# A change to a kernel

A Trainium2 kernel in Tile for eight cores. Each change is traced through the code before it is run; then its result is given, and at the end why.

## The inputs

From the reference program:

~~~python
D_MODEL = 1024
BATCH = 1
SEQ = 256
DEPTH = 1
CONV_DIM = 512
CONV_WIDTH = 31
CONV_GROUPS = 8
N_HEADS = 8
HEAD_DIM = 64
ATTN_DIM = N_HEADS * HEAD_DIM
Q_BLOCK = 128
N_EXPERTS = 64
TOP_K = 8
N_GROUPS = 8
TOPK_GROUPS = 4
EXPERT_DIM = 256
SHARED_DIM = 256
ROUTED_SCALE = 2.5
TOKEN_CHUNK_MAX = 1024
EPS = 1e-6
OFF_CONV = 0
OFF_Q = OFF_CONV + 2 * CONV_DIM
OFF_K = OFF_Q + ATTN_DIM
OFF_V = OFF_K + ATTN_DIM
OFF_F = OFF_V + ATTN_DIM
OFF_GC = OFF_F + N_HEADS
OFF_GA = OFF_GC + D_MODEL
IN_COLS = OFF_GA + D_MODEL
kernel_name = "hybrid_conformer_fox_moe_block"
_drawn_inputs = setup_float32
def setup_float32(seed: int = 0) -> dict:
    key = jax.random.key(0)
    ks = jax.random.split(key, 24)
    L, D = DEPTH, D_MODEL
    f32 = jnp.float32
    def nrm(k, shape, scale):
        return jax.random.normal(k, shape, f32) * scale
    return {
        "x": nrm(ks[0], (BATCH, SEQ, D), 1.0),
        "c": nrm(ks[1], (BATCH, D), 1.0),
        "w_ada": nrm(ks[2], (L, D, 6 * D), 0.1 * D ** -0.5),
        "b_ada": nrm(ks[3], (L, 6 * D), 0.02),
        "norm1_g": 1.0 + nrm(ks[4], (L, D), 0.02),
        "w_in": nrm(ks[5], (L, D, IN_COLS), D ** -0.5),
        "w_dw": nrm(ks[6], (L, CONV_WIDTH, CONV_DIM), CONV_WIDTH ** -0.5),
        "b_dw": nrm(ks[7], (L, CONV_DIM), 0.02),
        "conv_gn_g": 1.0 + nrm(ks[8], (L, CONV_DIM), 0.02),
        "conv_gn_b": nrm(ks[9], (L, CONV_DIM), 0.02),
        "w_conv_out": nrm(ks[10], (L, CONV_DIM, D), CONV_DIM ** -0.5),
        "q_norm_g": 1.0 + nrm(ks[11], (L, HEAD_DIM), 0.02),
        "k_norm_g": 1.0 + nrm(ks[12], (L, HEAD_DIM), 0.02),
        "b_forget": 2.0 + nrm(ks[13], (L, N_HEADS), 0.1),
        "w_attn_out": nrm(ks[14], (L, ATTN_DIM, D), ATTN_DIM ** -0.5),
        "w_out": nrm(ks[15], (L, D, D), D ** -0.5),
        "norm2_g": 1.0 + nrm(ks[16], (L, D), 0.02),
        "w_router": nrm(ks[17], (L, D, N_EXPERTS), D ** -0.5),
        "router_bias": nrm(ks[18], (L, N_EXPERTS), 0.01),
        "w_experts_gate_up": nrm(ks[19], (L, N_EXPERTS, D, 2 * EXPERT_DIM), D ** -0.5),
        "w_experts_down": nrm(ks[20], (L, N_EXPERTS, EXPERT_DIM, D), EXPERT_DIM ** -0.5),
        "w_shared_gate_up": nrm(ks[21], (L, D, 2 * SHARED_DIM), D ** -0.5),
        "w_shared_down": nrm(ks[22], (L, SHARED_DIM, D), SHARED_DIM ** -0.5),
    }
def setup_float32(seed=0):
    import zlib
    import numpy as np
    out = dict(_drawn_inputs(seed))
    spreads = {}
    factors = {'b_ada': 3.036,
     'norm1_g': 8.0,
     'w_dw': 2.863,
     'b_dw': 8.0,
     'conv_gn_g': 8.0,
     'conv_gn_b': 8.0,
     'q_norm_g': 8.0,
     'k_norm_g': 8.0,
     'b_forget': 8.0,
     'w_attn_out': 3.801,
     'norm2_g': 8.0,
     'router_bias': 6.606}
    for name, (base, spread) in spreads.items():
        noise = np.random.default_rng([zlib.crc32(name.encode()), seed]).standard_normal(out[name].shape)
        drawn = base * np.exp(spread * noise) if base else spread * noise
        out[name] = __import__('jax').numpy.asarray(drawn.astype(out[name].dtype))
    for name, factor in factors.items():
        out[name] = (out[name] * factor).astype(out[name].dtype)
    return out
def setup_inputs():
    return {k: jnp.asarray(v).astype(jnp.bfloat16) for k, v in setup_float32(0).items()}
~~~

## The kernel

This version passes the check below. Parts that the changes do not touch are left out, as marked.

~~~python
from concourse import bass, mybir
FP = mybir.dt.float32
BF = mybir.dt.bfloat16
AF = mybir.ActivationFunctionType
OP = mybir.AluOpType
AX = mybir.AxisListType
D = 1024
T = 256
KT = 8
OFF_Q, OFF_K, OFF_V, OFF_F, OFF_GC, OFF_GA = 1024, 1536, 2048, 2560, 2568, 3592
GROUPS = [list(range(8))]
EPS = 1e-6
def input_shard_spec():
    ax = ("core_a", "core_b", "hbm")
    return {
        "w_ada": (None, None, ax),
        "w_experts_gate_up": (None, ax, None, None),
        "w_experts_down": (None, ax, None, None),
    }
def kernel(tc, ins, outs):
    nc = tc.nc
    V, S, G, PE, SY = nc.vector, nc.scalar, nc.gpsimd, nc.tensor, nc.sync
    out = outs[0]
    pid = nc.partition_id()
    from contextlib import ExitStack
    with ExitStack() as st:
# ... lines 27 to 33 left out
        cvec = cst.tile([8, 128], BF, name="cvec")
        SY.dma_start(out=cvec[:], in_=ins["c"][0, :].rearrange("(r p) -> r p", p=128))
        xin = r1.tile([128, 2, D], BF, name="xin", offset=21536)
        for t in range(2):
            SY.dma_start(out=xin[:, t], in_=ins["x"][0, t * 128 : (t + 1) * 128, :])
        wada = r1.tile([128, KT, 768], BF, name="wada", offset=0)
        adav = ins["w_ada"][0].rearrange("(k p) c -> p k c", p=128)
        for i in range(4):
            SY.dma_start(out=wada[:, 2 * i : 2 * i + 2, :], in_=adav[:, 2 * i : 2 * i + 2, :])
        vec = cst.tile([64, 128], BF, name="vec")
        SY.dma_start(out=vec[0:48, :], in_=ins["b_ada"][0].rearrange("(r p) -> r p", p=128))
        SY.dma_start(out=vec[48:56, :], in_=ins["norm1_g"][0].rearrange("(r p) -> r p", p=128))
        SY.dma_start(out=vec[56:64, :], in_=ins["norm2_g"][0].rearrange("(r p) -> r p", p=128))
        dw = cst.tile([31, 2, 64], BF, name="dw")
        bdw = cst.tile([1, 64], BF, name="bdw")
        gnv = cst.tile([128, 2], BF, name="gnv")
        qkg = cst.tile([64, 2], BF, name="qkg")
        bfg = cst.tile([128, 1], BF, name="bfg")
        for j in range(2):
            SY.dma_start(out=dw[:, j, :], in_=ins["w_dw"][0][:, bass.ds(pid * 64, 64)])
        xown = cst.tile([32, D], BF, name="xown")
        SY.dma_start(out=xown[:], in_=ins["x"][0, bass.ds(pid * 32, 32), :])
        win = r1.tile([128, KT, 577], BF, name="win", offset=12288)
        winv = ins["w_in"][0].rearrange("(k p) c -> p k c", p=128)
        sections = []
        pos = 0
        for off, n in ((OFF_Q, 64), (OFF_K, 64), (OFF_V, 64), (OFF_F, 1), (0, 64), (512, 64), (OFF_GC, 128), (OFF_GA, 128)):
            sections.append((pos, off, n))
            pos += n
        def load_win(i):
            pos, off, n = sections[i]
            SY.dma_start(out=win[:, :, pos : pos + n], in_=winv[:, :, bass.ds(pid * n + off, n)])
        for i in range(2):
            load_win(i)
        modl = xch.tile([128, 6], FP, name="modl")
        moda = xch.tile([128, 8, 6], FP, name="moda")
        gc_s, ga_s = [xch.tile([128, 8, 32], FP, name=f"g{i}_s") for i in "ca"]
        gc_r, ga_r = [xch.tile([128, 8, 32], FP, name=f"g{i}_r") for i in "ca"]
        u_s = xch.tile([128, 8, 64], BF, name="u_s")
        u_r = xch.tile([128, 8, 64], BF, name="u_r")
        o_s = xch.tile([128, 8, 64], BF, name="o_s")
        o_r = xch.tile([128, 8, 64], BF, name="o_r")
        h_s = xch.tile([128, 256], BF, name="h_s")
        h_r = xch.tile([128, 8, 256], BF, name="h_r")
        cw_s = xch.tile([64, 32], BF, name="cw_s")
        cw_r = xch.tile([8, 8, 32], BF, name="cw_r")
        parts = ((0, 4), (4, 6), (6, 8))
        y_r = [xch.tile([128, 8, 32 * (b - a)], BF, name=f"y_r{i}") for i, (a, b) in enumerate(parts)]
        f_s = [xch.tile([32, 128 * (b - a)], BF, name=f"f_s{i}") for i, (a, b) in enumerate(parts)]
        f_all = xch.tile([128, 8, 256], BF, name="f_all")
# ... lines 84 to 91 left out
        def send(i, dst, src, **kw):
            inc = cc.remote_dma_broadcast_einops(dst, src, remote_sem=cc.sems[i], **kw)
            cc.wait_inc(cc.sems[i], inc, acquire=[dst])
        def rsqrt(dst, src, scale, n, pool):
            p = src.shape[0]
            ln = pool.tile([p, n], FP, name="ln", bufs=2)
            S.activation(ln[:], src, AF.Ln, bias=eps[:p], scale=scale)
            S.activation(dst, ln[:], AF.Exp, scale=-0.5)
        w1 = st.enter_context(tc.sbuf_pool(name="w1", bufs=1))
        p1 = st.enter_context(tc.psum_pool(name="p1", bufs=1))
        def ps(shape, dt=FP):
            return p1.tile(shape, dt, name="ps", bufs=8)
        idf = cst.tile([128, 128], FP, name="idf")
        G.memset(idf[:], 0.0)
        G.affine_select(out=idf[:], in_=idf[:], compare_op=OP.not_equal, fill=1.0, base=0, pattern=[[-1, 128]], channel_multiplier=1)
        idb = cst.tile([128, 128], BF, name="idb")
        V.tensor_copy(idb[:], idf[:])
        onf = cst.tile([128, 128], FP, name="onf")
        G.memset(onf[:], 1.0)
        onb = cst.tile([2, 128], BF, name="onb")
        G.memset(onb[:], 1.0)
        eps = cst.tile([128, 1], FP, name="eps")
        G.memset(eps[:], EPS)
        ntri = cst.tile([128, 256], BF, name="ntri")
        G.memset(ntri[:], -1.0)
        G.affine_select(out=ntri[:], in_=ntri[:], compare_op=OP.is_ge, fill=0.0, base=0, pattern=[[1, 256]], channel_multiplier=-1)
        msk = cst.tile([128, 128], BF, name="msk")
        G.memset(msk[:], 0.0)
        G.affine_select(out=msk[:], in_=msk[:], compare_op=OP.is_ge, fill=-1e30, base=0, pattern=[[-1, 128]], channel_multiplier=1)
        us = cst.tile([128, 286], BF, name="us")
        G.memset(us[:, 0:30], 0.0)
        st.enter_context(tc.manual_schedule())
        zz = cst.tile([128, 512], BF, name="zz")
        G.memset(zz[:], 0.0)
        def warm(n):
            w_ = ps([128, 512])
            for _ in range(n):
                PE.matmul(w_[:], lhsT=zz[:, 0:128], rhs=zz[:], start=True, stop=True)
        def gate(ap):
            G.memset(ap, 0.0)
        cps = ps([128, 8], BF)
        PE.transpose(cps[:], cvec[:], idb[:8, :8])
        cT = w1.tile([128, 8], FP, name="cT")
        V.tensor_copy(cT[:], cps[:])
        ec = w1.tile([128, 8], FP, name="ec")
        S.activation(ec[:], cT[:], AF.Exp, scale=-1.0)
        V.tensor_scalar(out=ec[:], in0=ec[:], scalar1=1.0, scalar2=None, op0=OP.add)
        V.reciprocal(ec[:], ec[:])
        sc = w1.tile([128, 8], FP, name="sc")
        V.tensor_tensor(out=sc[:], in0=cT[:], in1=ec[:], op=OP.mult)
        schl = w1.tile([128, 8, 2], BF, name="schl")
        V.tensor_copy(schl[:, :, 0], sc[:])
        V.tensor_tensor(out=schl[:, :, 1], in0=sc[:], in1=schl[:, :, 0], op=OP.subtract)
        ssx = w1.tile([128, 2], FP, name="ssx")
        xnT = r2.tile([128, KT, T], FP, name="xnT", offset=0)
        sqx = r2.tile([128, 2, D], FP, name="sqx", offset=8192)
        xT = [ps([128, 4, T], BF) for _ in range(2)]
        for t in range(2):
            for k in range(KT):
                PE.transpose(xT[k // 4][:, k % 4, t * 128 : (t + 1) * 128], xin[:, t, k * 128 : (k + 1) * 128], idb[:])
        S.activation(sqx[:, 0, :], xin[:, 0, :], AF.Square, accum_out=ssx[:, 0:1])
        V.scalar_tensor_tensor(out=sqx[:, 1, :], in0=xin[:, 1, :], scalar=1.0, in1=xin[:, 1, :], op0=OP.mult, op1=OP.mult, accum_out=ssx[:, 1:2])
        rsx = w1.tile([128, 2], FP, name="rsx")
        rsqrt(rsx[:], ssx[:], 1.0 / D, 2, w1)
        rsxb = w1.tile([128, 2, 128], FP, name="eg")
        V.tensor_copy(rsxb[:], rsx[:].unsqueeze(2).to_broadcast([128, 2, 128]))
        rbp = ps([128, T])
        for t in range(2):
            PE.matmul(rbp[:, t * 128 : (t + 1) * 128], lhsT=rsxb[:, t, :], rhs=idf[:], start=True, stop=True)
        rbs = w1.tile([128, T], FP, name="u32")
        S.copy(rbs[:], rbp[:])
        def normed(k2):
            V.tensor_tensor(out=xnT[:, 2 * k2 : 2 * k2 + 2, :], in0=xT[k2 // 2][:, 2 * (k2 % 2) : 2 * (k2 % 2) + 2, :], in1=rbs[:].unsqueeze(1).to_broadcast([128, 2, T]), op=OP.mult)
        normed(0)
        normed(1)
        mps = ps([128, 6, 2])
        for k in range(KT):
            for i in range(6):
                PE.matmul(mps[:, i, :], lhsT=wada[:, k, i * 128 : (i + 1) * 128], rhs=schl[:, k, :], start=(k == 0 and i == 0), stop=(k == KT - 1), skip_group_check=True)
        vps = ps([128, 64], BF)
        PE.transpose(vps[:], vec[:], idb[:64, :64])
        wtp = ps([128, 31], BF)
        PE.transpose(wtp[:], dw[:].rearrange("p a b -> p (a b)"), idb[:31, :31])
        xo_ps = ps([128, KT, 32], BF)
        for k in range(KT):
            PE.transpose(xo_ps[:, k, :], xown[:, k * 128 : (k + 1) * 128], idb[:32, :32])
        warm(6)
        V.tensor_reduce(out=modl[:], in_=mps[:], axis=AX.X, op=OP.add)
        normed(2)
        normed(3)
        inc = cc.remote_dma_broadcast_einops(moda[:], modl[:], remote_sem=cc.sems[0], repeat="R p f -> S p R f")
        gate(win[0:1, 0, 128:129])
        cc.wait_inc(cc.sems[0], inc, acquire=[moda[:]])
        for i in range(2, 8):
            load_win(i)
        SY.dma_start(out=bfg[:], in_=ins["b_forget"][0:1, bass.ds(pid, 1)].partition_broadcast(128))
        SY.dma_start(out=qkg[:, 0:1], in_=ins["q_norm_g"][0, :].unsqueeze(1))
        SY.dma_start(out=qkg[:, 1:2], in_=ins["k_norm_g"][0, :].unsqueeze(1))
        SY.dma_start(out=bdw[:], in_=ins["b_dw"][:, bass.ds(pid * 64, 64)])
        wc = r3.tile([128, 4, D], BF, name="wc", offset=0)
        SY.dma_start(out=wc[:], in_=ins["w_conv_out"][0].rearrange("(r p) n -> p r n", p=128))
        for h in range(2):
            SY.dma_start(out=gnv[h * 64 : h * 64 + 64, 0:1], in_=ins["conv_gn_g"][0, bass.ds(pid * 64, 64)].unsqueeze(1))
            SY.dma_start(out=gnv[h * 64 : h * 64 + 64, 1:2], in_=ins["conv_gn_b"][0, bass.ds(pid * 64, 64)].unsqueeze(1))
        wa = r3.tile([128, 4, D], BF, name="wa", offset=8192)
        SY.dma_start(out=wa[:], in_=ins["w_attn_out"][0].rearrange("(r p) n -> p r n", p=128))
        wo = r3.tile([128, KT, D], BF, name="wo", offset=16384)
        for i in range(2):
            SY.dma_start(out=wo[:, 4 * i : 4 * i + 4], in_=ins["w_out"][0].rearrange("(k p) n -> p k n", p=128)[:, 4 * i : 4 * i + 4])
        wr = cst.tile([128, KT, 64], BF, name="wr")
        SY.dma_start(out=wr[:], in_=ins["w_router"][0].rearrange("(k p) n -> p k n", p=128))
        rb = cst.tile([32, 64], BF, name="rb")
        SY.dma_start(out=rb[:], in_=ins["router_bias"][0:1, :].partition_broadcast(32))
        wsg = wts.tile([128, KT, 512], BF, name="wsg")
        wsgv = ins["w_shared_gate_up"][0].rearrange("(k p) n -> p k n", p=128)
        wsd = wts.tile([128, 2, D], BF, name="wsd")
        SY.dma_start(out=wsd[:], in_=ins["w_shared_down"][0].rearrange("(k p) n -> p k n", p=128))
        wg, wd = [None] * 8, [None] * 8
        late_g = {5: (r2, 0), 6: (r1, 0), 7: (r1, 8192)}
        late_d = {4: (r2, 12288), 5: (r2, 8192), 6: (r1, 16384), 7: (r1, 20480)}
        def load_expert(e, which, gated=False):
# ... lines 213 to 215 left out
            if e in late:
                a = late[e][0].tile(shape, BF, name=nm, offset=late[e][1])
            else:
                a = wts.tile(shape, BF, name=nm)
            if gated:
                gate(a[0:1, 0, 0:1])
            src = ins[("w_experts_gate_up", "w_experts_down")[which]][0, e]
            SY.dma_start(out=a[:], in_=src.rearrange("(k p) n -> p k n", p=128))
            (wg, wd)[which][e] = a
        vT = cst.tile([128, 64], FP, name="vT")
        V.tensor_copy(vT[:], vps[:])
        wdw = w1.tile([128, 31], FP, name="wdw")
        V.tensor_copy(wdw[:], wtp[:])
        id2 = w1.tile([128, 64], FP, name="id2")
        V.tensor_tensor(out=id2[:], in0=idf[:, 0:64], in1=idf[:, 64:128], op=OP.add)
        dg = w1.tile([128, 32, 64], BF, name="dg")
        xoT = cst.tile([128, KT, 32], FP, name="xoT")
        S.copy(xoT[:], xo_ps[:])
        mod = cst.tile([128, 48], FP, name="mod")
        V.tensor_tensor(out=mod[:], in0=moda[:].rearrange("p r f -> p (r f)"), in1=vT[:, 0:48], op=OP.add)
        a1 = cst.tile([128, 8], FP, name="a1")
        V.scalar_tensor_tensor(out=a1[:], in0=mod[:, 8:16], scalar=1.0, in1=vT[:, 48:56], op0=OP.add, op1=OP.mult)
        shl = w1.tile([128, 8, 2], BF, name="shl")
        V.tensor_copy(shl[:, :, 0], mod[:, 0:8])
        V.tensor_tensor(out=shl[:, :, 1], in0=mod[:, 0:8], in1=shl[:, :, 0], op=OP.subtract)
        swp = ps([2, 193])
        for k in range(KT):
            PE.matmul(swp[:], lhsT=shl[:, k, :], rhs=win[:, k, 0:193], start=(k == 0), stop=(k == KT - 1))
        hh = r2.tile([128, KT, T], BF, name="hh", offset=8192)
        hl = r2.tile([128, KT, T], BF, name="hl", offset=12288)
        for k in range(KT):
            if k in (3, 6):
                G.tensor_scalar(out=hh[:, k, :], in0=xnT[:, k, :], scalar1=a1[:, k : k + 1], scalar2=None, op0=OP.mult)
            else:
                S.mul(hh[:, k, :], xnT[:, k, :], a1[:, k : k + 1])
            V.scalar_tensor_tensor(out=hl[:, k, :], in0=xnT[:, k, :], scalar=a1[:, k : k + 1], in1=hh[:, k, :], op0=OP.mult, op1=OP.subtract)
        sws = w1.tile([2, 2, 193], BF, name="sws")
        S.copy(sws[:, 0, :], swp[:])
        V.tensor_tensor(out=sws[:, 1, :], in0=swp[:], in1=sws[:, 0, :], op=OP.subtract)
        G.tensor_tensor(out=dg[:, 0:31], in0=id2[:].unsqueeze(1).to_broadcast([128, 31, 64]), in1=wdw[:].unsqueeze(2).to_broadcast([128, 31, 64]), op=OP.mult)
        q_ = ps([128, 2, 193])
        def projq(k):
            for t in range(2):
                for j, hx in enumerate((hh, hl)):
                    PE.matmul(q_[:, t, :], lhsT=hx[:, k, t * 128 : (t + 1) * 128], rhs=win[:, k, 0:193], start=(k == 0 and j == 0 and t == 0), stop=False, skip_group_check=True)
        def projT(p_, c0, ks):
            for k in ks:
                for j, hx in enumerate((hh, hl)):
                    PE.matmul(p_[:], lhsT=win[:, k, c0 : c0 + 128], rhs=hx[:, k, :], start=(k == 0 and j == 0), stop=(k == KT - 1 and j == 1))
        ag, gc, ga = ps([128, T]), ps([128, T]), ps([128, T])
        bps = ps([128, 3, 2])
        def bias(i):
            for k in range(KT):
                PE.matmul(bps[:, i, :], lhsT=win[:, k, 193 + 128 * i : 321 + 128 * i], rhs=shl[:, k, :], start=(k == 0), stop=(k == KT - 1))
        for k in range(4):
            projq(k)
        for k in range(4, 8):
            projT(ag, 193, range(k - 4, k - 3))
            projq(k)
        for t in range(2):
            for j in range(2):
                PE.matmul(q_[:, t, :], lhsT=onb[:], rhs=sws[:, j, :], start=False, stop=(j == 1), skip_group_check=True)
        bias(0)
        projT(ag, 193, range(4, 8))
        for i in (1, 2):
            bias(i)
        sqj = w1.tile([128, 2, 128], FP, name="sqj")
        S.activation(sqj[:], q_[:, :, 0:128], AF.Square)
        bf32 = w1.tile([128, 1], FP, name="bf32")
        V.tensor_copy(bf32[:], bfg[:])
        fl = w1.tile([128, 2], FP, name="fl")
        V.tensor_scalar(out=fl[:], in0=q_[:, :, 192], scalar1=bf32[:], scalar2=None, op0=OP.add)
        fa = w1.tile([128, 2], FP, name="fa")
        V.scalar_tensor_tensor(out=fa[:], in0=fl[:], scalar=-1.0, in1=fl[:], op0=OP.mult, op1=OP.min)
        ssq = w1.tile([128, 4], FP, name="ssq")
        V.tensor_reduce(out=ssq[:], in_=sqj[:].rearrange("p t (j d) -> p (t j) d", j=2), axis=AX.X, op=OP.add)
        fe = w1.tile([128, 2], FP, name="fe")
        S.activation(fe[:], fa[:], AF.Exp)
        S.activation(fe[:], fe[:], AF.Ln, bias=onf[:, 0:1])
        rsq = w1.tile([128, 4], FP, name="rsq")
        rsqrt(rsq[:], ssq[:], 1.0 / 64, 4, w1)
        lf = w1.tile([128, 2], FP, name="lf")
        V.scalar_tensor_tensor(out=lf[:], in0=fl[:], scalar=0.0, in1=fe[:], op0=OP.min, op1=OP.subtract)
        qkn = w1.tile([128, 2, 2, 64], FP, name="qkn")
        V.tensor_tensor(out=qkn[:], in0=q_[:, :, 0:128].rearrange("p t (j d) -> p t j d", j=2), in1=rsq[:].rearrange("p (t j) -> p t j", t=2).unsqueeze(3).to_broadcast([128, 2, 2, 64]), op=OP.mult)
        bia3 = w1.tile([128, 3], FP, name="bia3")
        V.tensor_reduce(out=bia3[:], in_=bps[:], axis=AX.X, op=OP.add)
        eg = w1.tile([64, T], FP, name="eg")
        V.tensor_scalar(out=eg[:], in0=ag[64:128, :], scalar1=bia3[64:128, 0:1], scalar2=-40.0, op0=OP.add, op1=OP.max)
        S.activation(eg[:], eg[:], AF.Exp, scale=-1.0)
        lfl = w1.tile([128, 2, 2], BF, name="lfl")
        V.tensor_copy(lfl[:, :, 0], lf[:])
        V.tensor_tensor(out=lfl[:, :, 1], in0=lf[:], in1=lfl[:, :, 0], op=OP.subtract)
        lfb = w1.tile([128, 2, 2, 128], BF, name="lfb")
        G.tensor_copy(lfb[:], lfl[:].unsqueeze(3).to_broadcast([128, 2, 2, 128]))
        gqk = w1.tile([64, 2], FP, name="gqk")
        V.tensor_copy(gqk[:], qkg[:])
        gnf = w1.tile([128, 4], FP, name="gnf")
        V.tensor_copy(gnf[:, 0:2], gnv[:])
        V.tensor_scalar(out=gnf[:, 2:4], in0=gnv[:], scalar1=-1.0, scalar2=None, op0=OP.mult)
        gg = w1.tile([64, 1], FP, name="gg")
        V.scalar_tensor_tensor(out=gg[:], in0=gqk[:, 0:1], scalar=0.125, in1=gqk[:, 1:2], op0=OP.mult, op1=OP.mult)
        projT(gc, 321, range(3))
        qkT = ps([64, 2, T])
        for j in range(2):
            for t in range(2):
                PE.transpose(qkT[:, j, t * 128 : (t + 1) * 128], qkn[:, t, j, :], idf[:])
        projT(gc, 321, range(3, 8))
        qkh = w1.tile([64, 2, T], BF, name="qkh")
        qkl = w1.tile([64, 2, T], BF, name="qkl")
        S.mul(qkh[:, 0, :], qkT[:, 0, :], gg[:])
        S.copy(qkh[:, 1, :], qkT[:, 1, :])
        S.activation(eg[:], eg[:], AF.Ln, bias=onf[:64, 0:1])
        S.activation(eg[:], eg[:], AF.Exp, scale=-1.0)
        V.scalar_tensor_tensor(out=qkl[:, 0, :], in0=qkT[:, 0, :], scalar=gg[:], in1=qkh[:, 0, :], op0=OP.mult, op1=OP.subtract)
        V.tensor_tensor(out=qkl[:, 1, :], in0=qkT[:, 1, :], in1=qkh[:, 1, :], op=OP.subtract)
        u32 = w1.tile([64, T], FP, name="u32")
        V.scalar_tensor_tensor(out=u32[:], in0=ag[0:64, :], scalar=bia3[0:64, 0:1], in1=eg[:], op0=OP.add, op1=OP.mult)
        S.copy(us[0:64, 30:], u32[:])
        V.tensor_tensor(out=us[64:128, 30:], in0=u32[:], in1=us[0:64, 30:], op=OP.subtract)
        vhl = w1.tile([128, 2, 2, 2, 64], BF, name="vhl")
        vb = q_[:, :, 128:192].unsqueeze(2).to_broadcast([128, 2, 2, 64])
        S.copy(vhl[:, :, 0], vb)
        prb = w1.tile([128, 2, T], FP, name="prb")
        mx = w1.tile([128, 2], FP, name="mx")
        sm = w1.tile([128, 2], FP, name="sm")
        ri = w1.tile([128, 2], FP, name="ri")
        ss = [None, None]
        for t in (1, 0):
# ... lines 345 to 352 left out
            for i, (a, b) in enumerate(((qkh, qkh), (qkl, qkh), (qkh, qkl))):
                PE.matmul(s_[:, :n], lhsT=a[:, 0, t * 128 : (t + 1) * 128], rhs=b[:, 1, :n], start=False, stop=(i == 2), skip_group_check=True)
            V.tensor_reduce(out=mx[:, t : t + 1], in_=s_[:, :n], axis=AX.X, op=OP.max, negate=True)
            S.activation(prb[:, t, :n], s_[:, :n], AF.Exp, bias=mx[:, t : t + 1], accum_out=sm[:, t : t + 1])
        mv = w1.tile([128, 2, 2], FP, name="mv")
        rg = w1.tile([128, 2], FP, name="rg")
        cvs = [None, None]
        ey = w1.tile([128, 2, 128], FP, name="ey")
        y32 = w1.tile([128, 2, 128], FP, name="y32")
        def conv(t):
            cv = cvs[t] = ps([128, 64])
            PE.matmul(cv[:], lhsT=onb[0:1, :], rhs=bdw[:], start=True, stop=False)
            for k in range(31):
                PE.matmul(cv[:], lhsT=us[:, t * 128 + k : t * 128 + k + 128], rhs=dg[:, k, :], start=False, stop=(k == 30))
        def norm_stats(t):
            bs = w1.tile([128, 6], FP, name="bs", bufs=2)
            V.bn_stats(out=bs[:], in_=cvs[t][:])
            V.bn_aggr(out=mv[:, t, :], in_=bs[:])
            rsqrt(rg[:, t : t + 1], mv[:, t, 1:2], 1.0, 1, w1)
        def norm_apply(t):
            cn = w1.tile([128, 2, 64], FP, name="cn", bufs=2)
            V.tensor_scalar(out=cn[:], in0=cvs[t][:].unsqueeze(1).to_broadcast([128, 2, 64]), scalar1=mv[:, t, 0:1], scalar2=rg[:, t : t + 1], op0=OP.subtract, op1=OP.mult)
            return cn
        yT = ps([128, 2, 128])
        def turn(t, cn):
            PE.transpose(yT[:, t, :], cn[:].rearrange("p a b -> p (a b)"), idf[:])
        A2A = dict(rearrange="R p S f -> S p R f")
        conv(0)
        V.tensor_tensor(out=vhl[:, :, 1], in0=vb, in1=vhl[:, :, 0], op=OP.subtract)
        V.tensor_scalar(out=gc_s[:], in0=gc[:].rearrange("p (s f) -> p s f", s=8), scalar1=bia3[:, 1:2], scalar2=-40.0, op0=OP.add, op1=OP.max)
        conv(1)
        send(1, gc_r[:], gc_s[:], **A2A)
# ... lines 385 to 396 left out
        pth = w1.tile([128, 3, 128], BF, name="pth")
        ptl = w1.tile([128, 3, 128], BF, name="ptl")
        S.copy(pth[:], ptp[:])
        V.tensor_tensor(out=ptl[:], in0=ptp[:], in1=pth[:], op=OP.subtract)
        projT(ga, 449, range(4))
        turn(1, cn1)
        S.activation(ey[:], yT[:], AF.Exp, bias=gnf[:, 3:4], scale=gnf[:, 2:3])
        V.tensor_scalar(out=y32[:], in0=yT[:], scalar1=gnf[:, 0:1], scalar2=gnf[:, 1:2], op0=OP.mult, op1=OP.add)
        V.tensor_scalar(out=ey[:], in0=ey[:], scalar1=1e18, scalar2=None, op0=OP.min)
        S.activation(ey[:], ey[:], AF.Ln, bias=onf[:, 0:1])
        S.activation(ey[:], ey[:], AF.Exp, scale=-1.0)
        ops_ = ps([128, T])
        for t, blks in ((1, ((1, 0), (2, 1))), (0, ((0, 0),))):
            terms = [(i, t2, a, b) for a, b in ((0, pth), (1, pth), (0, ptl)) for i, t2 in blks]
            for n, (i, t2, a, b) in enumerate(terms):
                PE.matmul(ops_[:, t * 128 : (t + 1) * 128], lhsT=vhl[:, t2, a].rearrange("p a d -> p (a d)"), rhs=b[:, i, :], start=(n == 0), stop=(n == len(terms) - 1))
        projT(ga, 449, range(4, 8))
        ov = ops_[:].rearrange("p (s f) -> p s f", s=8)
        V.tensor_copy(o_s[:, :, 0:32], ov)
        V.tensor_tensor(out=o_s[:, :, 32:64], in0=ov, in1=o_s[:, :, 0:32], op=OP.subtract)
        send(3, o_r[:], o_s[:], **A2A)
        V.tensor_scalar(out=ga_s[:], in0=ga[:].rearrange("p (s f) -> p s f", s=8), scalar1=bia3[:, 2:3], scalar2=-40.0, op0=OP.add, op1=OP.max)
        send(12, ga_r[:], ga_s[:], **A2A)
        V.tensor_tensor(out=y32[:], in0=y32[:], in1=ey[:], op=OP.mult)
        tv = y32[:].rearrange("p t (s f) -> p (t s) f", s=4)
        S.copy(u_s[:, :, 0:32], tv)
        V.tensor_tensor(out=u_s[:, :, 32:64], in0=tv, in1=u_s[:, :, 0:32], op=OP.subtract)
        inc1 = cc.remote_dma_broadcast_einops(u_r[:], u_s[:], remote_sem=cc.sems[2], **A2A)
        gate(wsg[0:1, 0, 0:1])
        SY.dma_start(out=wsg[:], in_=wsgv)
        load_expert(0, 0)
        load_expert(0, 1)
        load_expert(1, 1)
        cc.wait_inc(cc.sems[2], inc1, acquire=[u_r[:]])
        def pairs(src, nm):
            c_ = w1.tile([128, 4, 64], BF, name=nm)
            v_ = src[:].rearrange("p (i j) f -> p i j f", j=2)
            V.tensor_copy(c_[0:64], v_[0:64, :, 0, :])
            V.tensor_copy(c_[64:128], v_[64:128, :, 1, :])
            return c_
        def sigm(src, nm):
            s_ = w1.tile([128, 8, 32], FP, name=nm)
            S.activation(s_[:], src[:], AF.Exp, scale=-1.0)
            S.activation(s_[:], s_[:], AF.Ln, bias=onf[:, 0:1])
            S.activation(s_[:], s_[:], AF.Exp, scale=-1.0)
            return s_
        def yproj(w_, src):
            p_ = [ps([128, 4, 64]) for _ in range(2)]
            for nt in range(8):
                for r in range(4):
                    PE.matmul(p_[nt // 4][:, nt % 4, :], lhsT=w_[:, r, nt * 128 : (nt + 1) * 128], rhs=src[:, r, :], start=(r == 0), stop=(r == 3))
            return p_
        def half(t, h):
            return t[:, 4 * h : 4 * h + 4]
        def fold(dst, p_, h):
            V.tensor_reduce(out=half(dst, h), in_=p_[h][:].rearrange("p k (j t) -> p k t j", j=2), axis=AX.X, op=OP.add)
        def tt(dst, x_, y_, op, h, eng=None):
            (eng or V).tensor_tensor(out=half(dst, h), in0=half(x_, h), in1=half(y_, h), op=op)
        def bk(ap):
            return ap.unsqueeze(2).to_broadcast([128, KT, 32])
        warm(5)
        oc = pairs(o_r, "oc_")
        a2 = cst.tile([128, 8], FP, name="a2")
        V.scalar_tensor_tensor(out=a2[:], in0=mod[:, 32:40], scalar=1.0, in1=vT[:, 56:64], op0=OP.add, op1=OP.mult)
        pa = yproj(wa, oc)
        sgc = sigm(gc_r, "eg")
        uc = pairs(u_r, "uc_")
        pc = yproj(wc, uc)
        sga = sigm(ga_r, "u32")
        ya = w1.tile([128, KT, 32], FP, name="sqj")
        yc = w1.tile([128, KT, 32], FP, name="qkn")
        mg = w1.tile([128, KT, 64], BF, name="qkh")
# ... lines 469 to 472 left out
        tt(ya, ya, sga, OP.mult, 0)
        tt(yc, yc, ya, OP.add, 0)
        fold(yc, pc, 1)
        S.copy(half(mg, 0)[:, :, 0:32], half(yc, 0))
        tt(yc, yc, sgc, OP.mult, 1)
        tt(ya, ya, sga, OP.mult, 1)
        V.tensor_tensor(out=half(mg, 0)[:, :, 32:64], in0=half(yc, 0), in1=half(mg, 0)[:, :, 0:32], op=OP.subtract)
        tt(yc, yc, ya, OP.add, 1)
        S.copy(half(mg, 1)[:, :, 0:32], half(yc, 1))
        V.tensor_tensor(out=half(mg, 1)[:, :, 32:64], in0=half(yc, 1), in1=half(mg, 1)[:, :, 0:32], op=OP.subtract)
        warm(4)
        xp = [ps([128, 4, 64]) for _ in range(2)]
        for kh in range(2):
# ... lines 486 to 488 left out
        x1 = w1.tile([128, KT, 32], FP, name="qkl")
        x1k = cst.tile([128, KT, 32], FP, name="x1k")
        sq = w1.tile([128, KT, 32], FP, name="lfb")
        h2 = w1.tile([128, KT, 32], FP, name="vhl")
        rp = ps([128, 32])
        g1b, a2b = bk(mod[:, 16:24]), bk(a2[:])
        sqr = w1.tile([128, 2, 32], FP, name="sqr")
        for h in range(2):
            fold(x1, xp, h)
            if h:
                V.tensor_reduce(out=sqr[:, 0, :], in_=half(sq, 0).rearrange("p k t -> p t k"), axis=AX.X, op=OP.add)
            tt(x1, x1, g1b, OP.mult, h)
            tt(x1k, x1, xoT, OP.add, h)
            S.activation(half(sq, h), half(x1k, h), AF.Square)
            tt(h2, x1k, a2b, OP.mult, h, G)
            if h:
                V.tensor_reduce(out=sqr[:, 1, :], in_=half(sq, 1).rearrange("p k t -> p t k"), axis=AX.X, op=OP.add)
        for h in range(2):
            PE.matmul(rp[:], lhsT=onf[:], rhs=sqr[:, h, :], start=(h == 0), stop=(h == 1))
        warm(5)
        rs2 = w1.tile([128, 32], FP, name="rs2")
        rsqrt(rs2[:], rp[:], 1.0 / D, 32, w1)
        V.tensor_tensor(out=h2[:], in0=h2[:], in1=rs2[:].unsqueeze(1).to_broadcast([128, KT, 32]), op=OP.mult)
        h2h = h_s[:].rearrange("p (k t) -> p k t", k=KT)
        V.tensor_tensor(out=h2h, in0=h2[:], in1=bk(mod[:, 24:32]), op=OP.add)
        inc4 = cc.remote_dma_broadcast_einops(h_r[:], h_s[:], remote_sem=cc.sems[4], repeat="R p f -> S p R f")
        load_expert(1, 0, gated=True)
        load_expert(2, 0)
        cc.wait_inc(cc.sems[4], inc4, acquire=[h_r[:]])
        V.tensor_tensor(out=h2[:], in0=h2[:], in1=bk(mod[:, 24:32]), op=OP.add)
        h2l = w1.tile([128, KT, 32], BF, name="h2l")
        V.tensor_tensor(out=h2l[:], in0=h2[:], in1=h2h, op=OP.subtract)
        warm(5)
        lp = ps([32, 64])
        for i, x_ in enumerate((h2h, h2l)):
# ... lines 524 to 529 left out
        y_s = [r3.tile([128, 8, 32 * (b - a)], BF, name=f"y_s{i}", offset=512 * a) for i, (a, b) in enumerate(parts)]
        cwb = r3.tile([128, 8, T], BF, name="cwb", offset=12288)
        acts = [r3.tile([128, 2, T], BF, name=f"ac{e}", offset=4096 + 1024 * e) for e in range(8)]
        sgs = [r3.tile([128, 2, T], BF, name=f"sg{e}", offset=16384 + 1024 * e) for e in range(2)]
        ucs = [r3.tile([128, 2, T], BF, name=f"uc{e}", offset=18432 + 1024 * e) for e in range(2)]
        acc = [None] * 8
        hsel = [r3.tile([128, KT, T], BF, name=f"hs{i}", offset=20480 + 4096 * i) for i in range(2)]
        rkb = r3.tile([128, 6, T], BF, name="rkb", offset=28672)
        iot = r3.tile([128, T], BF, name="iot", offset=31744)
        G.iota(iot[:], [[1, T]], base=1, channel_multiplier=0, allow_small_or_imprecise_dtypes=True)
        pcol = w1.tile([128, 2], FP, name="pcol")
        G.iota(pcol[:], [[128, 2]], base=1, channel_multiplier=1, allow_small_or_imprecise_dtypes=True)
        def gate_up_half(e, p_, j):
            for f in range(2):
                dst = p_[:, f, :].rearrange("p (r t) -> p r t", r=8)
                for k in range(KT):
                    PE.matmul(dst, lhsT=wg[e][:, k, j * 256 + f * 128 : j * 256 + f * 128 + 128], rhs=h_r[:, :, k * 32 : (k + 1) * 32], start=(k == 0), stop=(k == KT - 1))
        def act(e, up):
            uc = ucs[e % 2]
            V.tensor_tensor(out=uc[:], in0=up[:], in1=cwb[:, e, :].unsqueeze(1).to_broadcast([128, 2, T]), op=OP.mult)
            V.tensor_tensor(out=acts[e][:], in0=uc[:], in1=sgs[e % 2][:], op=OP.mult)
        def down(e, part):
            for nt in range(*parts[part]):
                if acc[nt] is None:
                    if nt < 6:
                        b_ = ps([128, 2, T])
                        acc[nt], acc[nt + 1] = b_[:, 0, :], b_[:, 1, :]
                    else:
                        b_ = ps([128, T])
                        acc[nt] = b_[:]
                for k in range(2):
                    PE.matmul(acc[nt], lhsT=wd[e][:, k, nt * 128 : (nt + 1) * 128], rhs=acts[e][:, k, :], start=(e == 0 and k == 0 and (nt >= 6 or nt % 2 == 0)), stop=(e == 7 and k == 1), skip_group_check=True)
        def evac(part):
            a, b = parts[part]
            yv = y_s[part][:].rearrange("p s (n t) -> p s n t", n=b - a)
            for nt in range(a, b):
                src, g2 = acc[nt].rearrange("p (s t) -> p s t", s=8), mod[:, 40 + nt : 41 + nt]
                if nt in (0, 1, 6):
                    V.tensor_scalar(out=yv[:, :, nt - a, :], in0=src, scalar1=g2, scalar2=None, op0=OP.mult)
                else:
                    S.mul(yv[:, :, nt - a, :], src, g2)
            send(6 + part, y_r[part][:], y_s[part][:], rearrange="R p S f -> S p R f")
        def finish1(part):
            a, b = parts[part]
            fp = ps([128, 32 * (b - a)])
            PE.matmul(fp[:], lhsT=idf[:], rhs=xs[:, a:b, :].rearrange("p k t -> p (k t)"), start=True, stop=False)
            if part == 2:
                warm(6)
            for r in range(8):
                PE.matmul(fp[:], lhsT=idb[:], rhs=y_r[part][:, r, :], start=False, stop=(r == 7))
            return fp
        def finish2(part, fp):
            a, b = parts[part]
            n = b - a
            fb = w1.tile([128, 4, 32], BF, name="fb", bufs=2)
# ... lines 585 to 590 left out
            for q in range(n // 2):
                c0 = a * 128 + q * 256
                SY.dma_start(out=out[0][:, c0 : c0 + 256].rearrange("(r p) f -> p r f", r=8), in_=f_r[part][q * 32 : (q + 1) * 32])
        gp0, up0 = ps([128, 2, T]), ps([128, 2, T])
        gate_up_half(0, gp0, 0)
        gate_up_half(0, up0, 1)
        scr = w1.tile([32, 64], FP, name="scr")
        S.activation(scr[:], lp[:], AF.Exp, scale=-1.0)
        S.copy(hsel[0][:].rearrange("p k (r t) -> p k r t", r=8), h_r[:].rearrange("p r (k t) -> p k r t", k=KT))
        V.tensor_scalar(out=scr[:], in0=scr[:], scalar1=1.0, scalar2=None, op0=OP.add)
        V.reciprocal(scr[:], scr[:])
        bia = w1.tile([32, 64], FP, name="bia")
        V.tensor_tensor(out=bia[:], in0=scr[:], in1=rb[:], op=OP.add)
        g8 = w1.tile([32, 8, 8], FP, name="g8")
        for g in range(8):
            V.max(out=g8[:, g, :], in_=bia[:, g * 8 : (g + 1) * 8])
        gs = w1.tile([32, 8], FP, name="gs")
        V.tensor_tensor(out=gs[:], in0=g8[:, :, 0], in1=g8[:, :, 1], op=OP.add)
        gt8 = w1.tile([32, 8], FP, name="gt8")
        V.max(out=gt8[:], in_=gs[:])
        V.memset(gt8[:, 4:8], 3e38)
        gr = w1.tile([32, 8], FP, name="gr")
        V.match_replace(out=gr[:], in_to_replace=gt8[:], in_values=gs[:], imm_value=-3e30)
        pen = w1.tile([32, 8], FP, name="pen")
        V.tensor_tensor(out=pen[:], in0=gr[:], in1=gs[:], op=OP.is_equal)
        b3 = bia[:].rearrange("p (g e) -> p g e", g=8)
        V.scalar_tensor_tensor(out=b3, in0=pen[:].unsqueeze(2).to_broadcast([32, 8, 8]), scalar=-1e30, in1=b3, op0=OP.mult, op1=OP.add)
        t8 = w1.tile([32, 8], FP, name="t8")
        V.max(out=t8[:], in_=bia[:])
        rep = w1.tile([32, 64], FP, name="rep")
        V.match_replace(out=rep[:], in_to_replace=t8[:], in_values=bia[:], imm_value=-3e30)
        sel = w1.tile([32, 64], FP, name="sel")
        V.tensor_tensor(out=sel[:], in0=rep[:], in1=bia[:], op=OP.not_equal)
        wsum = w1.tile([32, 1], FP, name="wsum")
        cw = w1.tile([32, 64], FP, name="cw")
        V.scalar_tensor_tensor(out=cw[:], in0=sel[:], scalar=1.0, in1=scr[:], op0=OP.mult, op1=OP.mult, accum_out=wsum[:])
        V.reciprocal(wsum[:], wsum[:])
        V.tensor_scalar(out=cw[:], in0=cw[:], scalar1=wsum[:], scalar2=2.5, op0=OP.mult, op1=OP.mult)
        sa = w1.tile([128, 2, 32], FP, name="sa")
        S.activation(sa[:], sp[:, 0:2, :], AF.Silu)
        sb = w1.tile([128, 2, 32], BF, name="sb")
        V.tensor_tensor(out=sb[:], in0=sa[:], in1=sp[:, 2:4, :], op=OP.mult)
# ... lines 633 to 635 left out
        w1_hn = w1.tile([128, 2, D], BF, name="dg")
# ... lines 637 to 653 left out
        xs = cst.tile([128, KT, 32], FP, name="xs")
        V.tensor_tensor(out=xs[:], in0=sdp[:], in1=bk(mod[:, 40:48]), op=OP.mult)
        V.tensor_tensor(out=xs[:], in0=xs[:], in1=x1k[:], op=OP.add)
        cwr = cw_r[:].rearrange("p r t -> p (r t)")
        mk = w1.tile([8, T], BF, name="sqj")
        V.tensor_scalar(out=mk[:], in0=cwr, scalar1=0.0, scalar2=None, op0=OP.is_gt)
        rk = w1.tile([8, T], FP, name="lfb")
        V.tensor_tensor_scan(out=rk[:], data0=onf[0:8, 0:1].to_broadcast([8, T]), data1=mk[:], initial=0.0, op0=OP.mult, op1=OP.add)
        rkm = w1.tile([8, T], BF, name="qkn")
        V.tensor_tensor(out=rkm[:], in0=rk[:], in1=mk[:], op=OP.mult)
        sels = [w1.tile([128, 2, T], BF, name=nm) for nm in ("eg", "u32")]
        selTs = [w1.tile([128, 2, T], BF, name=nm) for nm in ("ey", "y32")]
        ans = [w1.tile([128, 2, T], BF, name=nm) for nm in ("qkh", "qkl")]
        for an in ans:
            G.memset(an[:, 1, :], 0.0)
        def make_sel(e):
            for t in range(2):
                V.tensor_scalar(out=sels[e % 2][:, t, :], in0=iot[:], scalar1=rm[:, t, e : e + 1], scalar2=None, op0=OP.is_equal)
        def make_selT(e):
            for c in range(2):
                V.tensor_scalar(out=selTs[e % 2][:, c, :], in0=rkb[:, e - 2, :], scalar1=pcol[:, c : c + 1], scalar2=None, op0=OP.is_equal)
        def bcast(dst, src, e):
            cp = ps([128, 2, T])
            for j in range(2):
                PE.matmul(cp[:, j, :], lhsT=idb[0:8, e + j : e + j + 1].to_broadcast([8, 128]), rhs=src, start=True, stop=True)
            S.copy(dst, cp[:])
# ... lines 680 to 687 left out
        ni = w1.tile([1, 2, 8], mybir.dt.int32, name="ni")
        V.tensor_scalar(out=ni[:, 0, :], in0=npz[:], scalar1=1.0, scalar2=None, op0=OP.max)
        nx = w1.tile([1, 8], FP, name="nx")
        V.tensor_scalar(out=nx[:], in0=npz[:], scalar1=128.0, scalar2=127.0, op0=OP.is_gt, op1=OP.mult)
        V.tensor_scalar(out=ni[:, 1, :], in0=nx[:], scalar1=1.0, scalar2=None, op0=OP.add)
        rm = w1.tile([128, 2, 8], FP, name="rm")
# ... lines 694 to 711 left out
        def dyn(g, ap, e, regs=None):
            return ap.shape_from_register((regs or shp)[g][e - 2])
# ... lines 714 to 737 left out
        def gate_up_s(e):
            gp, up = ps([128, 2, T]), ps([128, 2, T])
            for f in range(4):
                for k in range(KT):
                    PE.matmul(dyn(PE, (gp, up)[f // 2][:, f % 2, :], e), lhsT=wg[e][:, k, f * 128 : (f + 1) * 128], rhs=dyn(PE, hsel[e % 2][:, k, :], e), start=(k == 0), stop=(k == KT - 1))
            S.activation(dyn(S, sgs[e % 2][:], e), dyn(S, gp[:], e), AF.Silu)
            V.tensor_copy(dyn(V, ucs[e % 2][:], e), dyn(V, up[:], e))
            V.tensor_tensor(out=ucs[e % 2][:], in0=ucs[e % 2][:], in1=sgs[e % 2][:], op=OP.mult)
        def turn_s(e):
            tp = ps([128, 2, T], BF)
            an = ans[e % 2]
            for f in range(2):
                PE.transpose(tp[:, 0, f * 128 : (f + 1) * 128], ucs[e % 2][:, f, 0:128], idb[:])
            for f in range(2):
                PE.matmul(dyn(PE, tp[:, 1, f * 128 : (f + 1) * 128], e, shm), lhsT=ucs[e % 2][:, f, 128:256], rhs=dyn(PE, idb[:], e, shm), is_transpose=True, start=True, stop=True)
            S.copy(an[:, 0, :], tp[:, 0, :])
            S.activation(dyn(S, an[:, 1, :].rearrange("p (f n) -> p f n", f=2), e, shm), dyn(S, tp[:, 1, :].rearrange("p (f n) -> p f n", f=2), e, shm), AF.Copy)
        def expand(e):
            xp_ = ps([128, 2, T])
            an, sT = ans[e % 2], selTs[e % 2]
            for f in range(2):
                PE.matmul(xp_[:, f, :], lhsT=an[:, 0, f * 128 : (f + 1) * 128], rhs=sT[:, 0, :], start=True, stop=False, skip_group_check=True)
                for h in range(2):
                    hs_ = slice(h * 128, h * 128 + 128)
                    PE.matmul(dyn(PE, xp_[:, f, hs_], e, shm), lhsT=an[:, 1, f * 128 : (f + 1) * 128], rhs=dyn(PE, sT[:, 1, hs_], e, shm), start=False, stop=True, skip_group_check=True)
            V.tensor_tensor(out=acts[e][:], in0=xp_[:], in1=cwb[:, e, :].unsqueeze(1).to_broadcast([128, 2, T]), op=OP.mult)
# ... lines 764 to 818 left out
~~~

## The check

Each version is built for the chip and then run in the instruction-level simulator with its race detector on. The run must end, and the outputs must be finite and agree with the reference within bounds. A version can fail by a data race, a semaphore race, a deadlock, NaN or inf, wrong values, a read of memory that it has not written, or a refusal by the build. The simulator fills memory that was never written with NaN and refuses most reads of bytes that still belong to an earlier tile. Tile gives a tile its slot at its first write; tiles of one tag take their slots in the order in which the code first writes them, while other ready work may be reordered; a deadlock over slots is found when the kernel is built.

## Change 1, to the kernel above

~~~diff
--- before.py
+++ after.py
@@ -41,18 +41,12 @@
         for i in range(4):
             SY.dma_start(out=wada[:, 2 * i : 2 * i + 2, :], in_=adav[:, 2 * i : 2 * i + 2, :])
         vec = cst.tile([64, 128], BF, name="vec")
-        SY.dma_start(out=vec[0:48, :], in_=ins["b_ada"][0].rearrange("(r p) -> r p", p=128))
-        SY.dma_start(out=vec[48:56, :], in_=ins["norm1_g"][0].rearrange("(r p) -> r p", p=128))
-        SY.dma_start(out=vec[56:64, :], in_=ins["norm2_g"][0].rearrange("(r p) -> r p", p=128))
         dw = cst.tile([31, 2, 64], BF, name="dw")
         bdw = cst.tile([1, 64], BF, name="bdw")
         gnv = cst.tile([128, 2], BF, name="gnv")
         qkg = cst.tile([64, 2], BF, name="qkg")
         bfg = cst.tile([128, 1], BF, name="bfg")
-        for j in range(2):
-            SY.dma_start(out=dw[:, j, :], in_=ins["w_dw"][0][:, bass.ds(pid * 64, 64)])
         xown = cst.tile([32, D], BF, name="xown")
-        SY.dma_start(out=xown[:], in_=ins["x"][0, bass.ds(pid * 32, 32), :])
         win = r1.tile([128, KT, 577], BF, name="win", offset=12288)
         winv = ins["w_in"][0].rearrange("(k p) c -> p k c", p=128)
         sections = []
@@ -63,7 +57,7 @@
         def load_win(i):
             pos, off, n = sections[i]
             SY.dma_start(out=win[:, :, pos : pos + n], in_=winv[:, :, bass.ds(pid * n + off, n)])
-        for i in range(2):
+        for i in range(4):
             load_win(i)
         modl = xch.tile([128, 6], FP, name="modl")
         moda = xch.tile([128, 8, 6], FP, name="moda")
@@ -149,10 +143,17 @@
         for t in range(2):
             for k in range(KT):
                 PE.transpose(xT[k // 4][:, k % 4, t * 128 : (t + 1) * 128], xin[:, t, k * 128 : (k + 1) * 128], idb[:])
+        warm(3)
         S.activation(sqx[:, 0, :], xin[:, 0, :], AF.Square, accum_out=ssx[:, 0:1])
         V.scalar_tensor_tensor(out=sqx[:, 1, :], in0=xin[:, 1, :], scalar=1.0, in1=xin[:, 1, :], op0=OP.mult, op1=OP.mult, accum_out=ssx[:, 1:2])
         rsx = w1.tile([128, 2], FP, name="rsx")
         rsqrt(rsx[:], ssx[:], 1.0 / D, 2, w1)
+        S.dma_start(out=vec[0:48, :], in_=ins["b_ada"][0].rearrange("(r p) -> r p", p=128))
+        S.dma_start(out=vec[48:56, :], in_=ins["norm1_g"][0].rearrange("(r p) -> r p", p=128))
+        S.dma_start(out=vec[56:64, :], in_=ins["norm2_g"][0].rearrange("(r p) -> r p", p=128))
+        for j in range(2):
+            S.dma_start(out=dw[:, j, :], in_=ins["w_dw"][0][:, bass.ds(pid * 64, 64)])
+        S.dma_start(out=xown[:], in_=ins["x"][0, bass.ds(pid * 32, 32), :])
         rsxb = w1.tile([128, 2, 128], FP, name="eg")
         V.tensor_copy(rsxb[:], rsx[:].unsqueeze(2).to_broadcast([128, 2, 128]))
         rbp = ps([128, T])
@@ -166,6 +167,8 @@
         normed(1)
         mps = ps([128, 6, 2])
         for k in range(KT):
+            if k == 6:
+                warm(1)
             for i in range(6):
                 PE.matmul(mps[:, i, :], lhsT=wada[:, k, i * 128 : (i + 1) * 128], rhs=schl[:, k, :], start=(k == 0 and i == 0), stop=(k == KT - 1), skip_group_check=True)
         vps = ps([128, 64], BF)
@@ -175,14 +178,14 @@
         xo_ps = ps([128, KT, 32], BF)
         for k in range(KT):
             PE.transpose(xo_ps[:, k, :], xown[:, k * 128 : (k + 1) * 128], idb[:32, :32])
-        warm(6)
+        warm(5)
         V.tensor_reduce(out=modl[:], in_=mps[:], axis=AX.X, op=OP.add)
         normed(2)
         normed(3)
         inc = cc.remote_dma_broadcast_einops(moda[:], modl[:], remote_sem=cc.sems[0], repeat="R p f -> S p R f")
-        gate(win[0:1, 0, 128:129])
+        gate(win[0:1, 0, 193:194])
         cc.wait_inc(cc.sems[0], inc, acquire=[moda[:]])
-        for i in range(2, 8):
+        for i in range(4, 8):
             load_win(i)
         SY.dma_start(out=bfg[:], in_=ins["b_forget"][0:1, bass.ds(pid, 1)].partition_broadcast(128))
         SY.dma_start(out=qkg[:, 0:1], in_=ins["q_norm_g"][0, :].unsqueeze(1))
@@ -239,8 +242,6 @@
         V.tensor_copy(shl[:, :, 0], mod[:, 0:8])
         V.tensor_tensor(out=shl[:, :, 1], in0=mod[:, 0:8], in1=shl[:, :, 0], op=OP.subtract)
         swp = ps([2, 193])
-        for k in range(KT):
-            PE.matmul(swp[:], lhsT=shl[:, k, :], rhs=win[:, k, 0:193], start=(k == 0), stop=(k == KT - 1))
         hh = r2.tile([128, KT, T], BF, name="hh", offset=8192)
         hl = r2.tile([128, KT, T], BF, name="hl", offset=12288)
         for k in range(KT):
@@ -249,9 +250,6 @@
             else:
                 S.mul(hh[:, k, :], xnT[:, k, :], a1[:, k : k + 1])
             V.scalar_tensor_tensor(out=hl[:, k, :], in0=xnT[:, k, :], scalar=a1[:, k : k + 1], in1=hh[:, k, :], op0=OP.mult, op1=OP.subtract)
-        sws = w1.tile([2, 2, 193], BF, name="sws")
-        S.copy(sws[:, 0, :], swp[:])
-        V.tensor_tensor(out=sws[:, 1, :], in0=swp[:], in1=sws[:, 0, :], op=OP.subtract)
         G.tensor_tensor(out=dg[:, 0:31], in0=id2[:].unsqueeze(1).to_broadcast([128, 31, 64]), in1=wdw[:].unsqueeze(2).to_broadcast([128, 31, 64]), op=OP.mult)
         q_ = ps([128, 2, 193])
         def projq(k):
@@ -263,24 +261,30 @@
                 for j, hx in enumerate((hh, hl)):
                     PE.matmul(p_[:], lhsT=win[:, k, c0 : c0 + 128], rhs=hx[:, k, :], start=(k == 0 and j == 0), stop=(k == KT - 1 and j == 1))
         ag, gc, ga = ps([128, T]), ps([128, T]), ps([128, T])
-        bps = ps([128, 3, 2])
+        bps0, bps = ps([128, 1, 2]), ps([128, 2, 2])
         def bias(i):
             for k in range(KT):
-                PE.matmul(bps[:, i, :], lhsT=win[:, k, 193 + 128 * i : 321 + 128 * i], rhs=shl[:, k, :], start=(k == 0), stop=(k == KT - 1))
+                PE.matmul(bps[:, i - 1, :] if i else bps0[:, 0, :], lhsT=win[:, k, 193 + 128 * i : 321 + 128 * i], rhs=shl[:, k, :], start=(k == 0), stop=(k == KT - 1))
         for k in range(4):
             projq(k)
+        for k in range(KT):
+            PE.matmul(swp[:], lhsT=shl[:, k, :], rhs=win[:, k, 0:193], start=(k == 0), stop=(k == KT - 1))
+        sws = w1.tile([2, 2, 193], BF, name="sws")
+        S.copy(sws[:, 0, :], swp[:])
+        V.tensor_tensor(out=sws[:, 1, :], in0=swp[:], in1=sws[:, 0, :], op=OP.subtract)
         for k in range(4, 8):
-            projT(ag, 193, range(k - 4, k - 3))
             projq(k)
+        bias(0)
         for t in range(2):
             for j in range(2):
                 PE.matmul(q_[:, t, :], lhsT=onb[:], rhs=sws[:, j, :], start=False, stop=(j == 1), skip_group_check=True)
-        bias(0)
-        projT(ag, 193, range(4, 8))
+        projT(ag, 193, range(8))
         for i in (1, 2):
             bias(i)
         sqj = w1.tile([128, 2, 128], FP, name="sqj")
         S.activation(sqj[:], q_[:, :, 0:128], AF.Square)
+        bia3 = w1.tile([128, 3], FP, name="bia3")
+        V.tensor_reduce(out=bia3[:, 0:1], in_=bps0[:], axis=AX.X, op=OP.add)
         bf32 = w1.tile([128, 1], FP, name="bf32")
         V.tensor_copy(bf32[:], bfg[:])
         fl = w1.tile([128, 2], FP, name="fl")
@@ -296,18 +300,19 @@
         rsqrt(rsq[:], ssq[:], 1.0 / 64, 4, w1)
         lf = w1.tile([128, 2], FP, name="lf")
         V.scalar_tensor_tensor(out=lf[:], in0=fl[:], scalar=0.0, in1=fe[:], op0=OP.min, op1=OP.subtract)
-        qkn = w1.tile([128, 2, 2, 64], FP, name="qkn")
-        V.tensor_tensor(out=qkn[:], in0=q_[:, :, 0:128].rearrange("p t (j d) -> p t j d", j=2), in1=rsq[:].rearrange("p (t j) -> p t j", t=2).unsqueeze(3).to_broadcast([128, 2, 2, 64]), op=OP.mult)
-        bia3 = w1.tile([128, 3], FP, name="bia3")
-        V.tensor_reduce(out=bia3[:], in_=bps[:], axis=AX.X, op=OP.add)
         eg = w1.tile([64, T], FP, name="eg")
         V.tensor_scalar(out=eg[:], in0=ag[64:128, :], scalar1=bia3[64:128, 0:1], scalar2=-40.0, op0=OP.add, op1=OP.max)
         S.activation(eg[:], eg[:], AF.Exp, scale=-1.0)
+        S.activation(eg[:], eg[:], AF.Ln, bias=onf[:64, 0:1])
+        S.activation(eg[:], eg[:], AF.Exp, scale=-1.0)
+        qkn = w1.tile([128, 2, 2, 64], FP, name="qkn")
+        V.tensor_tensor(out=qkn[:], in0=q_[:, :, 0:128].rearrange("p t (j d) -> p t j d", j=2), in1=rsq[:].rearrange("p (t j) -> p t j", t=2).unsqueeze(3).to_broadcast([128, 2, 2, 64]), op=OP.mult)
         lfl = w1.tile([128, 2, 2], BF, name="lfl")
         V.tensor_copy(lfl[:, :, 0], lf[:])
         V.tensor_tensor(out=lfl[:, :, 1], in0=lf[:], in1=lfl[:, :, 0], op=OP.subtract)
         lfb = w1.tile([128, 2, 2, 128], BF, name="lfb")
         G.tensor_copy(lfb[:], lfl[:].unsqueeze(3).to_broadcast([128, 2, 2, 128]))
+        V.tensor_reduce(out=bia3[:, 1:3], in_=bps[:], axis=AX.X, op=OP.add)
         gqk = w1.tile([64, 2], FP, name="gqk")
         V.tensor_copy(gqk[:], qkg[:])
         gnf = w1.tile([128, 4], FP, name="gnf")
@@ -325,8 +330,6 @@
         qkl = w1.tile([64, 2, T], BF, name="qkl")
         S.mul(qkh[:, 0, :], qkT[:, 0, :], gg[:])
         S.copy(qkh[:, 1, :], qkT[:, 1, :])
-        S.activation(eg[:], eg[:], AF.Ln, bias=onf[:64, 0:1])
-        S.activation(eg[:], eg[:], AF.Exp, scale=-1.0)
         V.scalar_tensor_tensor(out=qkl[:, 0, :], in0=qkT[:, 0, :], scalar=gg[:], in1=qkh[:, 0, :], op0=OP.mult, op1=OP.subtract)
         V.tensor_tensor(out=qkl[:, 1, :], in0=qkT[:, 1, :], in1=qkh[:, 1, :], op=OP.subtract)
         u32 = w1.tile([64, T], FP, name="u32")
~~~

### Trace

1. Hunks in order.
 - Six SY loads of `vec`, `dw` and `xown` leave their place; the tiles stay declared.
 - `load_win` runs 0..3 early instead of 0..1.
 - `warm(3)` is added after the `xT` transposes, with a new `ps` tile.
 - The six loads return on `S`, after `rsqrt(rsx...)`.
 - `warm(1)` enters the `mps` loop at k=6, and `warm(6)` becomes `warm(5)`.
 - The gate moves from column 128 to 193; the late loads become 4..7.
 - The `swp` matmuls and `sws` move behind `projq(0..3)`.
 - `bps` [128,3,2] splits into `bps0` [128,1,2] and `bps` [128,2,2].
 - `bias(0)` moves ahead of the `onb` matmuls; `ag` becomes one run of 8.
 - `bia3` is filled in two reduces; the Ln/Exp of `eg` moves up, `qkn` moves down.

2. Moved loads: who writes `vec`, `dw` and `xown` before they are read? `vec` rows 0:48, 48:56 and 56:64 cover all 64; `dw[:, j, :]` for j=0,1 covers [31,2,64]; `xown` is written whole. Their readers, `PE.transpose(vps[:], vec[:]...)`, the `wtp` transpose and the eight `xo_ps` transposes, all stand later in the code, so Tile gives each a wait on the DMAs. The Trainium skill's DMA page treats a DMA issued from ACT as HWDGE just like one from SP, and no cast or accumulate is asked for. The Scalar queue holds the `rsqrt` activations before and `S.copy(rbs...)` after; nothing that those six loads wait on comes from later Scalar work.

3. Is `pid` usable on the Scalar queue? `pid = nc.partition_id()` is taken from `nc`, not from `SY`; printed uses before the change are on `SY` only. `bass.ds(pid * 64, 64)` on `S` needs the value there. Nothing printed binds it to one engine, and nothing printed proves it for Scalar. This stays a small open risk, not a finding.

4. Early `win` columns. Sections start at 0, 64, 128, 192, 193, 257, 321, 449. Loads 0..3 cover 0:193, exactly what `projq` and `swp` read. `win` occupies 12288 + 8·577·2 = 21520 bytes at its end; `wada` ends at 12288 and `xin` starts at 21536, so an earlier write there hits neither.

5. The gate. Would the memset destroy a loaded column? `gate(win[0:1, 0, 193:194])` zeroes element 193, which is the first column of section 4. The next write is `load_win(4)`, 193:257, which must follow the memset and rewrites it. Column 128, now loaded early, is no longer touched. Closed by `for i in range(4, 8)`.

6. `warm(3)` and `warm(1)`. Both use `zz`, memset before `warm` is defined, and a tile of their own with `start=True, stop=True`. A `ps` tile is [128,512] FP, 2048 bytes, one bank, so `start` at k=6 cannot clear bits of `mps`: the PSUM page limits the clear to the bank holding the output. `mps` continues at k=6 and 7 with its bits intact.

7. PSUM slots early. First writes: `cps`, `xT0`, `xT1`, warm, `rbp`, `mps`, warm, `vps`, `wtp`, `xo_ps`, warm. At the last warm the tiles with readers pending are `xT1`, `mps`, `vps`, `wtp` and `xo_ps`; with the warm tile that is 6 of 8. `xT0` ended with `normed(1)`, and `rbp` with `rbs`. If a slot of `xT1` were demanded, `normed(2)` and `normed(3)` wait on Vector only behind `V.tensor_reduce(out=modl...)`, which needs matmuls already ahead of that warm on PE; no cycle.

8. PSUM slots in the middle. The new order is `q_`, `swp`, `bps0`, `ag`, `bps`, `gc`, `qkT`, then the scores. `vps`, `wtp` and `xo_ps` are read by `vT`, `wdw` and `xoT`, all ahead of `hh`. At `gc` six tiles exist at most; `qkT` makes seven. By then `swp` is drained by `sws`, `bps0` by the first reduce; `qkT` cannot start before `qkn`, which follows the `eg` read of `bps0`'s result.

9. Could a fixed rotation stop it? Counting from `cps` as 0, `q_` is 11, so tile 19 would want its slot. If the two printed score tiles are 18 and 19, the second would wait for `V.tensor_tensor(out=vhl[:, :, 1]...)`, which stands on Vector behind that score's own `mx` reduce: a cycle. But the scheduler allocates slots from a free pool, not by rotation, and at that point `swp`, `bps0` and `bps` are free as soon as their reduces and copies end. Lines 345 to 352 are left out; on the printed tiles the live set is `q_`, `ag`, `gc`, `qkT` and two scores, six of eight. No failure follows.

10. `swp` in the middle of the `q_` group. `swp` has its own bank, so its `start` at k=0 leaves `q_` bits alone. `q_` keeps one start, at k=0, j=0, t=0; t=1 finds clear bits and overwrites, k=1..7 add, and the `onb` matmuls add last with `stop=(j == 1)`. `sws` is written by `S.copy` and a Vector subtract before those matmuls read it. On Scalar, the copy follows all `S.mul` into `hh`; on Vector the subtract follows all `hl`. PE needs `hh`/`hl` of 0..3, then gives `swp`; no wait runs backwards.

11. `bias`. For i=0 the output is `bps0[:, 0, :]`; for i=1,2 `bps[:, 0, :]` and `bps[:, 1, :]`. The weight columns 193, 321 and 449 stay. Group i=2 clears bits in the `bps` bank only after group i=1 is finished; data remains. Each reduce has the right shape: [128,1,2] to `bia3[:, 0:1]`, [128,2,2] to `bia3[:, 1:3]`.

12. Readers of `bia3`. `eg` reads `bia3[64:128, 0:1]` and `u32` reads `bia3[0:64, 0:1]`, after the first reduce. `gc_s` reads 1:2, `ga_s` reads 2:3, both after the second reduce. No column is read unwritten.

13. `eg` chain and `ag`. `projT(ag, 193, range(8))` gives start at k=0, j=0 and stop at k=7, j=1: the same 16 products. The value path stays Exp, Ln with bias 1, Exp with scale −1, now directly adjacent on Scalar; Tile places the read-after-write waits. `u32` reads the final `eg`. The `eg` tag's earlier tile `rsxb` ended with the `rbp` matmuls.

14. Weighing. Every moved reader still follows its writers, the PSUM groups keep separate banks, and the slot count stays under eight on the printed tiles. The riskiest new access is the gated write into `win`, closed by `load_win(4)` rewriting column 193; the remaining doubts are `pid` on the Scalar queue and the unseen score lines. The forecast is that the version passes.

Verdict before the run: it passes the check (chance of passing: 86 in 100).

### Result

The version passed the check.

## Why change 1 passed

A near version read memory that it had not written, or went out of bounds:

~~~text
concourse.bass_interp.WorkerFailure: Worker process crashed during simulation: 1 (exit code 1), 2 (exit code 1), 4 (exit code 1), 5 (exit code 1), 6 (exit code 1), 7 (exit code 1), 8 (exit code 1)
Worker 1 raised RuntimeError: Attempt to read data for psum tensor ps_376 (id: 12) accessed memory that's potentially conflicting with
- ps_215 (line 97, id: 2)
(The other workers' errors are in this exception's `raised`, and on stderr.)
~~~

From that version to this one (the hunks that bear on the fault; 2 others are left out):

~~~diff
--- before.py
+++ after.py
@@ -251,7 +251,4 @@
                 S.mul(hh[:, k, :], xnT[:, k, :], a1[:, k : k + 1])
             V.scalar_tensor_tensor(out=hl[:, k, :], in0=xnT[:, k, :], scalar=a1[:, k : k + 1], in1=hh[:, k, :], op0=OP.mult, op1=OP.subtract)
-        sws = w1.tile([2, 2, 193], BF, name="sws")
-        S.copy(sws[:, 0, :], swp[:])
-        V.tensor_tensor(out=sws[:, 1, :], in0=swp[:], in1=sws[:, 0, :], op=OP.subtract)
         G.tensor_tensor(out=dg[:, 0:31], in0=id2[:].unsqueeze(1).to_broadcast([128, 31, 64]), in1=wdw[:].unsqueeze(2).to_broadcast([128, 31, 64]), op=OP.mult)
         q_ = ps([128, 2, 193])
@@ -265,12 +262,15 @@
                     PE.matmul(p_[:], lhsT=win[:, k, c0 : c0 + 128], rhs=hx[:, k, :], start=(k == 0 and j == 0), stop=(k == KT - 1 and j == 1))
         ag, gc, ga = ps([128, T]), ps([128, T]), ps([128, T])
-        bps = ps([128, 3, 2])
+        bps0, bps = ps([128, 1, 2]), ps([128, 2, 2])
         def bias(i):
             for k in range(KT):
-                PE.matmul(bps[:, i, :], lhsT=win[:, k, 193 + 128 * i : 321 + 128 * i], rhs=shl[:, k, :], start=(k == 0), stop=(k == KT - 1))
+                PE.matmul(bps[:, i - 1, :] if i else bps0[:, 0, :], lhsT=win[:, k, 193 + 128 * i : 321 + 128 * i], rhs=shl[:, k, :], start=(k == 0), stop=(k == KT - 1))
         for k in range(4):
             projq(k)
         for k in range(KT):
             PE.matmul(swp[:], lhsT=shl[:, k, :], rhs=win[:, k, 0:193], start=(k == 0), stop=(k == KT - 1))
+        sws = w1.tile([2, 2, 193], BF, name="sws")
+        S.copy(sws[:, 0, :], swp[:])
+        V.tensor_tensor(out=sws[:, 1, :], in0=swp[:], in1=sws[:, 0, :], op=OP.subtract)
         for k in range(4, 8):
             projq(k)
~~~

The place most open to breakage is the PSUM handling around the moved `swp` block and the split bias sums. Two things bear on it. First, `bias(0)` now writes its own tile, `bps0`, and its early reduce reads `in_=bps0[:]`, while `bias(1)` and `bias(2)` write `bps`, reduced later by `in_=bps[:]`. Second, `sws` and its two reads of `swp` are written after the loop that fills `swp`.

The near version differs in both. There `S.copy(sws[:, 0, :], swp[:])` stood before any matmul into `swp`, a read ahead of the tile's first write. Its run stopped with a read of `ps_376` that was "potentially conflicting with" `ps_215`: bytes still belonging to an earlier PSUM tile. The message does not name the variables, but its ids fit `swp`, whose read came before its write gave it the slot: counted from one in the order of this version's `ps(...)` calls, `swp` is the twelfth and the first tile of `xT` the second, as in "id: 12" and "id: 2". The rule, from the statement of the check, is that Tile gives a tile its slot at its first write and the simulator refuses most reads of bytes that still belong to an earlier tile.

The `bps` split is not needed to explain that message. The near version's reduces of `bps` are not printed, and whether the split was needed is not run.

On a chip. No chip run of this version is shown, and a pass in the simulator leaves that open.

The trace in hindsight. Step 10 decided it: `sws` stands after the `swp` matmuls and before the `onb` matmuls; steps 11 and 12 close the bias split. Step 7's "6 of 8" holds: five tiles have readers pending and the warm tile is the sixth. Step 9's "Counting from `cps` as 0, `q_` is 11" holds too: by the first writes listed in step 7 the last warm is 10, and `q_` is first written before `swp`. The pass settles step 3's doubt on `pid` in the Scalar queue and step 9's on the unseen score lines, which rested on left-out lines.

To carry over. When matmuls into a PSUM tile are moved later, check that every read of that tile moves behind them too, since the slot comes only with the first write.
